# A change to a kernel

A Trainium2 kernel in Tile. Each change is traced through the code before it is run; then its result is given, and at the end why.

## The inputs

From the reference program:

~~~python
D_MODEL = 2048
BATCH = 1
SEQ = 2048
DEPTH = 1
N_MIXERS = 4
N_SWA = (DEPTH + 3) // N_MIXERS
N_RWKV = (DEPTH + 2) // N_MIXERS
N_MLSTM = (DEPTH + 1) // N_MIXERS
N_FOX = DEPTH // N_MIXERS
SWA_HEAD_DIM = 64
SWA_HEADS = D_MODEL // SWA_HEAD_DIM
SWA_KV_HEADS = SWA_HEADS // 8
SWA_GROUP = SWA_HEADS // SWA_KV_HEADS
SWA_WIDTH = SWA_HEADS * SWA_HEAD_DIM
SWA_KV_WIDTH = SWA_KV_HEADS * SWA_HEAD_DIM
SWA_IN = 2 * SWA_WIDTH + 2 * SWA_KV_WIDTH
SWA_WINDOW = 128
SWA_BLOCK = 128
REL_BUCKETS = 32
REL_MAX_DIST = 128
RWKV_HEAD_DIM = 64
RWKV_HEADS = D_MODEL // RWKV_HEAD_DIM
RWKV_DECAY_LORA = 96
RWKV_AAA_LORA = 96
RWKV_N_MIX = 6
MLSTM_HEADS = 8
MLSTM_V_DIM = D_MODEL // MLSTM_HEADS
MLSTM_QK_DIM = MLSTM_V_DIM // 2
MLSTM_QK_WIDTH = MLSTM_HEADS * MLSTM_QK_DIM
MLSTM_V_WIDTH = MLSTM_HEADS * MLSTM_V_DIM
MLSTM_IN = 2 * MLSTM_QK_WIDTH + 3 * MLSTM_V_WIDTH + 2 * MLSTM_HEADS
MLSTM_CHUNK = 128
FOX_HEAD_DIM = 64
FOX_HEADS = D_MODEL // FOX_HEAD_DIM
RMS_EPS = 1e-6
~~~

The reference program's inputs, by name, type and shape:

~~~text
x: float32 [1, 2048, 2048]
rel_bias: float32 [32, 32]
swa_norm: float32 [1, 2048]
swa_w_in: float32 [1, 2048, 4608]
swa_q_gain: float32 [1, 64]
swa_k_gain: float32 [1, 64]
swa_sinks: float32 [1, 32]
swa_w_out: float32 [1, 2048, 2048]
rwkv_norm: float32 [0, 2048]
rwkv_mix: float32 [0, 6, 2048]
rwkv_w_in: float32 [0, 4, 2048, 2048]
rwkv_w0: float32 [0, 2048]
rwkv_w_lora1: float32 [0, 2048, 96]
rwkv_w_lora2: float32 [0, 96, 2048]
rwkv_a0: float32 [0, 2048]
rwkv_a_lora1: float32 [0, 2048, 96]
rwkv_a_lora2: float32 [0, 96, 2048]
rwkv_k_k: float32 [0, 2048]
rwkv_k_a: float32 [0, 2048]
rwkv_r_k: float32 [0, 32, 64]
rwkv_gn_w: float32 [0, 2048]
rwkv_gn_b: float32 [0, 2048]
rwkv_w_out: float32 [0, 2048, 2048]
mlstm_norm: float32 [0, 2048]
mlstm_w_in: float32 [0, 2048, 8208]
mlstm_b_i: float32 [0, 8]
mlstm_b_f: float32 [0, 8]
mlstm_h_gain: float32 [0, 8, 256]
mlstm_w_out: float32 [0, 2048, 2048]
fox_norm: float32 [0, 2048]
fox_w_in: float32 [0, 2048, 8224]
fox_b_f: float32 [0, 32]
fox_q_gain: float32 [0, 64]
fox_k_gain: float32 [0, 64]
fox_w_out: float32 [0, 2048, 2048]
~~~

## The kernel

This version passes the check below.

~~~python
import math
from contextlib import ExitStack
import concourse.bass as bass
import concourse.tile as tile
from concourse import bass_utils, mybir
from concourse.masks import make_identity
from concourse._compat import with_exitstack
F32 = mybir.dt.float32
F32R = mybir.dt.float32r
I8 = mybir.dt.int8
AF = mybir.ActivationFunctionType
ALU = mybir.AluOpType
AX = mybir.AxisListType
P = 128
D = 2048
S = 2048
KT = D // P
HALF = 1024
NB = HALF // P
CH = 512
HEADS = 32
DH = 64
EPS = 1e-6
RAW = 4
NEG = -1e30
@with_exitstack
def swa_layer_kernel(ctx: ExitStack, tc: tile.TileContext, xT: bass.AP, x: bass.AP, w_in: bass.AP,
                     w_out: bass.AP, g_norm: bass.AP, q_gain: bass.AP, k_gain: bass.AP,
                     sinks: bass.AP, band: bass.AP, out: bass.AP):
    nc = tc.nc
    PSUM, DRAM = bass.MemoryType.PSUM, bass.MemoryType.DRAM
    const = ctx.enter_context(tc.tile_pool(name="const", bufs=1))
    big = ctx.enter_context(tc.tile_pool(name="big", bufs=2 * KT))
    st = ctx.enter_context(tc.tile_pool(name="st", bufs=2))
    evp = ctx.enter_context(tc.tile_pool(name="evp", bufs=4))
    at = ctx.enter_context(tc.tile_pool(name="at", bufs=2))
    dram = ctx.enter_context(tc.tile_pool(name="dram", bufs=1, space=DRAM))
    ps_acc = ctx.enter_context(tc.tile_pool(name="ps_acc", bufs=2, space=PSUM))
    ps_s = ctx.enter_context(tc.tile_pool(name="ps_s", bufs=1, space=PSUM))
    ps_t = ctx.enter_context(tc.tile_pool(name="ps_t", bufs=1, space=PSUM))
    ps_o = ctx.enter_context(tc.tile_pool(name="ps_o", bufs=1, space=PSUM))
    k_sp = [dram.tile([2, P, S], F32, name=f"k_sp{g}") for g in range(4)]
    v_sp = [dram.tile([S, P], F32, name=f"v_sp{g}") for g in range(4)]
    o_sp = [dram.tile([2, P, KT, P], F32, name=f"o_sp{t}") for t in range(S // P // 2)]
    r_sp = [dram.tile([NB, P], F32, name=f"r_sp{c}") for c in range(2)]
    ident = const.tile([P, P], F32, name="ident")
    make_identity(nc, ident)
    maskU = const.tile([P, P], I8, name="maskU")
    nc.gpsimd.memset(maskU, 1)
    nc.gpsimd.affine_select(out=maskU, in_=maskU, pattern=[[1, P]], compare_op=ALU.is_gt,
                            fill=0.0, base=0, channel_multiplier=-1)
    negt = const.tile([P, 1], F32, name="negt")
    nc.gpsimd.memset(negt, NEG)
    mhalf = const.tile([P, 16], F32, name="mhalf")
    nc.gpsimd.memset(mhalf, -0.5)
    gT = const.tile([P, KT], F32, name="gT")
    nc.sync.dma_start(out=gT, in_=g_norm)
    ones = const.tile([P, 1], F32, name="ones")
    nc.gpsimd.memset(ones, 1.0)
    msum = const.tile([P, NB, 4], F32, name="msum")
    eps_t = const.tile([P, S // P], F32, name="eps_t")
    rstd = const.tile([P, S // P], F32, name="rstd")
    zero = nc.gpsimd.to_reg(0.0)
    def load_big(kind, c, ks=range(KT), cuts=(0, HALF), xsq=None):
        hi, lo = [], []
        for k in ks:
            raw = st.tile([P, HALF], F32, tag="raw", name="raw", bufs=RAW)
            h = big.tile([P, HALF], F32R, tag="big", name="bigh")
            l = big.tile([P, HALF], F32R, tag="big", name="bigl")
            src = xT if kind == "x" else w_out
            for a, b in zip(cuts, cuts[1:]):
                nc.sync.dma_start(out=raw[:, a:b], in_=src[k * P:(k + 1) * P, c * HALF + a:c * HALF + b])
                if xsq:
                    square_sums(k, raw, a, b, xsq)
                if kind == "x":
                    nc.scalar.activation(out=h[:, a:b], in_=raw[:, a:b], func=AF.Copy, scale=gT[:, k:k + 1])
                    nc.vector.scalar_tensor_tensor(out=l[:, a:b], in0=raw[:, a:b], scalar=gT[:, k:k + 1],
                                                   in1=h[:, a:b].bitcast(F32), op0=ALU.mult, op1=ALU.subtract)
                else:
                    nc.scalar.copy(out=h[:, a:b], in_=raw[:, a:b])
                    nc.vector.tensor_tensor(out=l[:, a:b], in0=raw[:, a:b], in1=h[:, a:b].bitcast(F32), op=ALU.subtract)
            hi.append(h)
            lo.append(l)
        return hi, lo
    def load_stat(src, qs=range(2), cuts=(0, HALF)):
        parts = []
        for q in qs:
            raw = st.tile([P, HALF], F32, tag="raw", name="raw", bufs=RAW)
            for a, b in zip(cuts, cuts[1:]):
                nc.sync.dma_start(out=raw[:, a:b].rearrange("p (k c) -> p k c", c=P),
                                  in_=src[:, q * 8 + a // P:q * 8 + b // P, :])
            for n in range(2):
                h = st.tile([P, CH], F32R, tag="wh", name="wh", bufs=3)
                l = st.tile([P, CH], F32R, tag="wl", name="wl", bufs=3)
                for a, b in zip(cuts, cuts[1:]):
                    a, b = max(a - n * CH, 0), min(b - n * CH, CH)
                    if a < b:
                        r = raw[:, n * CH + a:n * CH + b]
                        nc.scalar.copy(out=h[:, a:b], in_=r)
                        nc.vector.tensor_tensor(out=l[:, a:b], in0=r, in1=h[:, a:b].bitcast(F32), op=ALU.subtract)
                parts.append((h, l))
        return parts
    def gemm(stat, res, acc=None, ks=range(KT)):
        if acc is None:
            acc = ps_acc.tile([P, HALF], F32, tag="acc", name="acc")
        for k in ks:
            h, l = stat[k // 4]
            cs = slice((k % 4) * P, (k % 4 + 1) * P)
            for n in range(2):
                nc.tensor.matmul(acc[:, n * CH:(n + 1) * CH], h[:, cs], res[0][k][:, n * CH:(n + 1) * CH],
                                 start=(k == 0), stop=False)
            for n in range(2):
                nc.tensor.matmul(acc[:, n * CH:(n + 1) * CH], h[:, cs], res[1][k][:, n * CH:(n + 1) * CH],
                                 start=False, stop=False)
            for n in range(2):
                nc.tensor.matmul(acc[:, n * CH:(n + 1) * CH], l[:, cs], res[0][k][:, n * CH:(n + 1) * CH],
                                 start=False, stop=(k == KT - 1))
        return acc
    def square_sums(k, raw, a, b, xsq):
        for i in range(a, b, CH):
            cs = slice(i, i + CH)
            if k == 0:
                nc.scalar.activation(out=xsq[i // CH], in_=raw[:, cs], func=AF.Square)
            else:
                sq = evp.tile([P, CH], F32, tag="ev", name="xq")
                nc.scalar.activation(out=sq, in_=raw[:, cs], func=AF.Square)
                nc.gpsimd.tensor_tensor(out=xsq[i // CH], in0=xsq[i // CH], in1=sq, op=ALU.add)
    def block_sums(b):
        for i in range(4):
            xs = evp.tile([P, CH], F32, tag="ev", name="xb")
            nc.sync.dma_start(out=xs, in_=x[b * P:(b + 1) * P, i * CH:(i + 1) * CH])
            nc.scalar.activation(out=xs, in_=xs, func=AF.Square, accum_out=msum[:, b % NB, i:i + 1])
    def stats(c, xsq=None):
        bs = slice(c * NB, (c + 1) * NB)
        ms = at.tile([P, NB], F32, tag="ms", name="ms")
        if xsq:
            ss = ps_t.tile([P, NB], F32, tag="t", name="xss")
            for b in range(NB):
                nc.tensor.matmul(ss[:, b:b + 1], xsq[b // 4][:, b % 4 * P:(b % 4 + 1) * P], ones, start=True, stop=True)
        else:
            ss = at.tile([P, NB], F32, tag="xss", name="xss", bufs=1)
            nc.vector.tensor_reduce(out=ss, in_=msum, op=ALU.add, axis=AX.X)
        nc.vector.tensor_scalar(out=ms, in0=ss, scalar1=1.0 / D, scalar2=EPS, op0=ALU.mult, op1=ALU.add)
        nc.vector.tensor_scalar(out=eps_t[:, bs], in0=ms, scalar1=EPS, scalar2=None, op0=ALU.mult)
        nc.gpsimd.tensor_tensor(out=rstd[:, bs], in0=ms, in1=mhalf[:, 0:NB], op=ALU.pow)
        tp = ps_o.tile([P, CH], F32, tag="o", name="tp")
        nc.tensor.transpose(out=tp[0:NB, 0:P], in_=rstd[:, bs], identity=ident)
        rr = at.tile([P, CH], F32, tag="lg", name="rr")
        nc.vector.tensor_copy(out=rr[0:NB, 0:P], in_=tp[0:NB, 0:P])
        nc.sync.dma_start(out=r_sp[c][:, :], in_=rr[0:NB, 0:P])
    def load_rb(c):
        rb = const.tile([P, HALF], F32, tag="rb", name=f"rb{c}")
        nc.sync.dma_start(out=rb, in_=r_sp[c].rearrange("b p -> (b p)").partition_broadcast(P))
        return rb
    def evac_q(acc, c):
        part = at.tile([P, 32], F32, tag="part", name="part", bufs=1)
        par2 = at.tile([P, 32], F32, tag="par2", name="par2", bufs=1)
        qs = []
        for n in range(2):
            a = acc[:, n * CH:(n + 1) * CH]
            qq = at.tile([P, 2, CH], F32R, tag="qq", name="qq", bufs=3)
            for h in range(2):
                hs, ls = slice(h * DH, (h + 1) * DH), slice((1 - h) * DH, (2 - h) * DH)
                nc.scalar.copy(out=qq[hs, h], in_=a[hs])
                nc.vector.tensor_tensor(out=qq[ls, h], in0=a[hs], in1=qq[hs, h].bitcast(F32), op=ALU.subtract)
            qs.append(qq)
            sq = evp.tile([P, CH], F32, tag="ev", name="sq")
            nc.scalar.activation(out=sq, in_=a, func=AF.Square)
            sqt = evp.tile([P, CH], F32, tag="ev", name="sqt")
            nc.vector.transpose(out=sqt, in_=sq)
            nc.vector.tensor_reduce(out=part[:, n * 16:(n + 1) * 16], in_=sqt.rearrange("p (j f) -> p j f", f=32),
                                    op=ALU.add, axis=AX.X)
        aq = at.tile([P, 2, NB], F32, tag="aq", name="aq", bufs=1)
        for h in range(2):
            r = slice(h * DH, h * DH + 32)
            nc.vector.tensor_copy(out=par2[r], in_=part[h * DH + 32:(h + 1) * DH])
            for j in range(4):
                nc.vector.tensor_tensor(out=aq[j * 32:(j + 1) * 32, h], in0=part[r].rearrange("p (b j) -> p b j", j=4)[:, :, j],
                                        in1=par2[r].rearrange("p (b j) -> p b j", j=4)[:, :, j], op=ALU.add)
        nc.vector.scalar_tensor_tensor(
            out=aq, in0=aq, scalar=1.0 / DH, in1=eps_t[:, c * NB:(c + 1) * NB].unsqueeze(1).broadcast_to([P, 2, NB]),
            op0=ALU.mult, op1=ALU.add)
        rq = at.tile([P, 2, NB], F32, tag="rq", name="rq", bufs=3)
        nc.gpsimd.tensor_tensor(out=rq.rearrange("p h b -> p (h b)"), in0=aq.rearrange("p h b -> p (h b)"),
                                in1=mhalf, op=ALU.pow)
        return qs, rq
    def scratch(acc, n):
        if all(acc is not a for a in accs):
            return acc[:, n * CH:(n + 1) * CH]
        pool, tag = ((ps_t, "t"), (ps_o, "o"))[n]
        return pool.tile([P, CH], F32, tag=tag, name="tr")
    def copy_out(acc):
        cs = [evp.tile([P, CH], F32, tag="ev", name="kv") for _ in range(2)]
        for n in range(2):
            nc.scalar.copy(out=cs[n], in_=acc[:, n * CH:(n + 1) * CH])
        return cs
    def evac_k(acc, c, pair, kcs):
        ts = []
        ak = at.tile([P, NB, 2], F32, tag="ak", name="ak", bufs=1)
        for n, kc in enumerate(kcs):
            t = scratch(acc, n)
            for j in range(4):
                nc.tensor.transpose(out=t[:, j * P:(j + 1) * P], in_=kc[:, j * P:(j + 1) * P], identity=ident)
            sq = evp.tile([P, CH], F32, tag="ev", name="ksq")
            nc.scalar.activation(out=sq, in_=t, func=AF.Square)
            nc.vector.tensor_reduce(out=ak[:, n * 4:(n + 1) * 4].rearrange("p b g -> p (b g)"),
                                    in_=sq.rearrange("p (a d) -> p a d", d=DH), op=ALU.add, axis=AX.X)
            ts.append(t)
        nc.vector.scalar_tensor_tensor(
            out=ak, in0=ak, scalar=1.0 / DH, in1=eps_t[:, c * NB:(c + 1) * NB].unsqueeze(2).broadcast_to([P, NB, 2]),
            op0=ALU.mult, op1=ALU.add)
        rk = at.tile([P, 2 * NB], F32, tag="rk", name="rk", bufs=1)
        nc.gpsimd.tensor_tensor(out=rk, in0=ak.rearrange("p b g -> p (b g)"), in1=mhalf, op=ALU.pow)
        for n, t in enumerate(ts):
            kn = evp.tile([P, CH], F32, tag="ev", name="kn")
            nc.vector.tensor_tensor(out=kn.rearrange("p (a d) -> p a d", d=DH), in0=t.rearrange("p (a d) -> p a d", d=DH),
                                    in1=rk[:, n * 8:(n + 1) * 8].unsqueeze(2).broadcast_to([P, 8, DH]), op=ALU.mult)
            for j in range(4):
                nc.tensor.transpose(out=t[:, j * P:(j + 1) * P], in_=kn[:, j * P:(j + 1) * P], identity=ident)
        for n, t in enumerate(ts):
            kh = evp.tile([P, CH], F32R, tag="ev", name="kh")
            nc.scalar.activation(out=kh, in_=t, func=AF.Copy, scale=gk)
            kl = evp.tile([P, CH], F32R, tag="ev", name="kl")
            nc.vector.scalar_tensor_tensor(out=kl, in0=t, scalar=gk, in1=kh.bitcast(F32), op0=ALU.mult, op1=ALU.subtract)
            cs = slice(c * HALF + n * CH, c * HALF + (n + 1) * CH)
            for g in range(2):
                gs = slice(g * DH, (g + 1) * DH)
                for i, src in enumerate((kh, kl)):
                    for r in range(2):
                        nc.sync.dma_start(out=k_sp[2 * pair + g][i, r * DH:(r + 1) * DH, cs], in_=src[gs].bitcast(F32))
    def evac_v(acc, c, pair, vcs):
        for n, vc in enumerate(vcs):
            t = scratch(acc, n)
            for j in range(4):
                nc.tensor.transpose(out=t[:, j * P:(j + 1) * P], in_=vc[:, j * P:(j + 1) * P], identity=ident)
            for m in range(2):
                vt = evp.tile([P, 2, 2, 2, DH], F32R, tag="ev", name="vhl")
                for j in range(2):
                    b = c * NB + n * 4 + m * 2 + j
                    tj = t[:, (m * 2 + j) * P:(m * 2 + j + 1) * P].rearrange("p (g d) -> p g d", d=DH)
                    nc.scalar.activation(out=vt[:, j, :, 0, :], in_=tj, func=AF.Copy, scale=rstd[:, b:b + 1])
                    nc.vector.scalar_tensor_tensor(out=vt[:, j, :, 1, :], in0=tj, scalar=rstd[:, b:b + 1],
                                                   in1=vt[:, j, :, 0, :].bitcast(F32), op0=ALU.mult, op1=ALU.subtract)
                t0 = c * HALF + n * CH + m * 2 * P
                for g in range(2):
                    nc.sync.dma_start(
                        out=v_sp[2 * pair + g][t0:t0 + 2 * P, :].rearrange("(j p) e -> p j e", p=P),
                        in_=vt[:, :, g].bitcast(F32).rearrange("p j s d -> p j (s d)"))
    def evac_g(acc, rb):
        gs = []
        for n in range(2):
            cs = slice(n * CH, (n + 1) * CH)
            h = evp.tile([P, CH], F32, tag="ev", name="gh")
            nc.vector.scalar_tensor_tensor(out=h, in0=acc[:, cs], scalar=0.5, in1=rb[:, cs], op0=ALU.mult, op1=ALU.mult)
            gt = at.tile([P, CH], F32, tag="gt", name="gt", bufs=3)
            nc.scalar.activation(out=gt, in_=h, func=AF.Tanh)
            nc.vector.scalar_tensor_tensor(out=gt, in0=gt, scalar=1.0, in1=h, op0=ALU.add, op1=ALU.mult)
            gs.append(gt)
        return gs
    def evac_out(acc, t, c):
        xs = st.tile([P, HALF], F32, tag="raw", name="xs", bufs=RAW)
        co = slice(c * HALF, (c + 1) * HALF)
        nc.sync.dma_start(out=xs, in_=x[t * P:(t + 1) * P, co])
        for n in range(2):
            cs = slice(n * CH, (n + 1) * CH)
            nc.vector.tensor_tensor(out=xs[:, cs], in0=acc[:, cs], in1=xs[:, cs], op=ALU.add)
        nc.sync.dma_start(out=out[t * P:(t + 1) * P, co], in_=xs)
    def load_bias(cb):
        bt = at.tile([P, 2, P], F32, tag="bias", name="bias")
        nc.sync.dma_start(out=bt, in_=band[cb])
        return bt
    def load_kv(g, c, n):
        kk = at.tile([P, 2, 5 * P], F32R, tag="kk", name="kk")
        vv = at.tile([P, 5, P], F32R, tag="vv", name="vv")
        j = c * NB + n * 4
        lo = 0 if j else 1
        ts = slice((j - 1 + lo) * P, (j + 4) * P)
        nc.sync.dma_start(out=kk[:, :, lo * P:].bitcast(F32), in_=k_sp[g][:, :, ts].rearrange("i p t -> p i t"))
        nc.sync.dma_start(out=vv[:, lo:].bitcast(F32), in_=v_sp[g][ts, :].rearrange("(b p) e -> p b e", p=P))
        return kk, vv
    def unit(cb, j, qq, rq, gt, kk, vv, bt):
        i0 = j % 4
        hs = slice(2 * cb, 2 * cb + 2)
        first = j == 0
        s = ps_s.tile([P, 2, 2, 2 * P], F32, tag="s", name="s")
        for b in range(2):
            lo = P if first and b == 0 else 0
            for h in range(2):
                for i in range(2):
                    nc.tensor.matmul(s[:, b, h, lo:], qq[:, h, (i0 + b) * P:(i0 + b + 1) * P],
                                     kk[:, i, (i0 + b) * P + lo:(i0 + b + 2) * P], start=(i == 0), stop=(i == 1))
        if first:
            mask = maskU.unsqueeze(1).broadcast_to([P, 2, P])
            nc.vector.copy_predicated(out=s[:, 0, :, P:], mask=mask, data=negt.unsqueeze(2).broadcast_to([P, 2, P]))
            nc.vector.copy_predicated(out=s[:, 1, :, P:], mask=mask, data=s[:, 1, :, 0:P])
        else:
            sf = s.rearrange("p b h k -> p (b h) k")
            nc.vector.copy_predicated(out=sf[:, :, P:], mask=maskU.unsqueeze(1).broadcast_to([P, 4, P]), data=sf[:, :, 0:P])
        lg = at.tile([P, 2, 2, P], F32, tag="lg", name="lg")
        for b in range(2):
            for h in range(2):
                r = rq[:, h, j % NB + b:j % NB + b + 1]
                nc.vector.scalar_tensor_tensor(out=lg[:, b, h], in0=s[:, b, h, P:], scalar=r, in1=bt[:, h, :],
                                               op0=ALU.mult, op1=ALU.add)
        lf = lg.rearrange("p b h k -> p (b h) k")
        mx = at.tile([P, 2, 2], F32, tag="mx", name="mx")
        nc.vector.tensor_reduce(out=mx.rearrange("p b h -> p (b h)"), in_=lf, op=ALU.max, axis=AX.X)
        nm = at.tile([P, 2, 2], F32, tag="nm", name="nm")
        nc.vector.scalar_tensor_tensor(out=nm, in0=mx, scalar=-1.0, in1=nsink[:, hs].unsqueeze(1).broadcast_to([P, 2, 2]),
                                       op0=ALU.mult, op1=ALU.min)
        es = at.tile([P, 2, 2], F32, tag="es", name="es")
        nc.vector.tensor_tensor(out=es, in0=nm, in1=sink[:, hs].unsqueeze(1).broadcast_to([P, 2, 2]), op=ALU.add)
        den = at.tile([P, 2, 2], F32, tag="den", name="den")
        for b in range(2):
            for h in range(2):
                nc.scalar.activation(out=lg[:, b, h], in_=lg[:, b, h], func=AF.Exp, bias=nm[:, b, h:h + 1],
                                     accum_out=den[:, b, h:h + 1])
        nc.scalar.activation(out=es, in_=es, func=AF.Exp)
        nc.vector.tensor_tensor(out=den, in0=den, in1=es, op=ALU.add)
        nc.vector.reciprocal(out=den, in_=den)
        nc.vector.tensor_tensor(out=lf, in0=lf, in1=den.rearrange("p b h -> p (b h)").unsqueeze(2).broadcast_to([P, 4, P]),
                                op=ALU.mult)
        t = ps_t.tile([P, 4, P], F32, tag="t", name="pt")
        for i in range(4):
            nc.tensor.transpose(out=t[:, i, :], in_=lf[:, i, :], identity=ident)
        ph = at.tile([P, 4, P], F32R, tag="ph", name="ph", bufs=1)
        nc.scalar.copy(out=ph, in_=t)
        pl = at.tile([P, 4, P], F32R, tag="pl", name="pl", bufs=1)
        nc.vector.tensor_tensor(out=pl, in0=t, in1=ph.bitcast(F32), op=ALU.subtract)
        cur, prev = [], []
        for n, src in (("php", ph), ("plp", pl)):
            dst = at.tile([P, 4, P], F32R, tag=n, name=n, bufs=1)
            nc.gpsimd.affine_select(out=dst, in_=src.bitcast(F32), pattern=[[0, 4], [-1, P]], compare_op=ALU.is_gt,
                                    fill=zero, base=0, channel_multiplier=1)
            nc.gpsimd.affine_select(out=src, in_=src.bitcast(F32), pattern=[[0, 4], [1, P]], compare_op=ALU.is_ge,
                                    fill=zero, base=0, channel_multiplier=-1)
            prev.append(dst)
            cur.append(src)
        o = ps_o.tile([P, 4, P], F32, tag="o", name="o")
        for b in range(2):
            terms = [] if first and b == 0 else [(vv[:, i0 + b, :], p) for p in prev]
            terms += [(vv[:, i0 + b + 1, :], p) for p in cur]
            for i, (v, p) in enumerate(terms):
                nc.tensor.matmul(o[:, 2 * b:2 * b + 2, :], v, p[:, 2 * b:2 * b + 2, :],
                                 start=(i == 0), stop=(i == len(terms) - 1))
        bot = at.tile([DH, 4, P], F32, tag="bot", name="bot", bufs=1)
        nc.scalar.copy(out=bot, in_=o[DH:P])
        og = at.tile([P, 2, P], F32, tag="og", name="og", bufs=1)
        for h in range(2):
            nc.vector.tensor_tensor(out=og[h * DH:(h + 1) * DH], in0=o[0:DH, h::2, :], in1=bot[:, h::2, :], op=ALU.add)
        nc.vector.tensor_tensor(out=og, in0=og, in1=gt[:, i0 * P:(i0 + 2) * P].rearrange("p (b q) -> p b q", b=2), op=ALU.mult)
        nc.sync.dma_start(out=o_sp[j // 2][:, :, cb, :].rearrange("b p q -> p b q"), in_=og)
    steps = []
    for c in range(2):
        for pair in range(2):
            steps += [("k", c, pair), ("v", c, pair)]
            for i in range(8):
                steps += [("g", c, pair * 8 + i), ("q", c, pair * 8 + i)]
    for c in range(2):
        steps += [("o", c, t) for t in range(S // P)]
    def stat_src(step):
        kind, c, i = step
        if kind == "o":
            return o_sp[i // 2][i % 2]
        return w_in[{"q": 0, "k": 16, "v": 18, "g": 20}[kind] + i]
    units = {}
    for n, (kind, c, i) in enumerate(steps):
        if kind == "q":
            for b in range(0, NB, 2):
                units.setdefault(n + 1 + b // 4, []).append((i, c * NB + b))
    def evacuate(step, acc, copies=None):
        kind, c, i = step
        if kind == "q":
            queries[i, c] = evac_q(acc, c)
        elif kind == "k":
            with tc.high_priority(offset=400):
                evac_k(acc, c, i, copies or copy_out(acc))
        elif kind == "v":
            evac_v(acc, c, i, copies or copy_out(acc))
        elif kind == "g":
            gates[i, c] = evac_g(acc, rb)
        else:
            evac_out(acc, i, c)
    queries, gates, bias, kv = {}, {}, {}, {}
    s0, s1 = stat_src(steps[0]), stat_src(steps[1])
    st0, st1, res = [], [], ([], [])
    accs = [ps_acc.tile([P, HALF], F32, tag="acc", name="acc") for _ in range(2)]
    xsq = [at.tile([P, CH], F32, tag="bias", name="xsq") for _ in range(2)]
    for q in range(2):
        st0 += load_stat(s0, [q], (0, HALF) if q else (0, 2 * P, HALF))
        for k in range(q * 8, q * 8 + 8):
            h, l = load_big("x", 0, [k], (0, HALF) if k else (0, CH, HALF), xsq)
            res[0].extend(h)
            res[1].extend(l)
            if k % 8 == 0:
                st1 += load_stat(s1, [q])
            gemm(st0, res, accs[0], [k])
            gemm(st1, res, accs[1], [k])
    stat = load_stat(stat_src(steps[2]))
    gk = const.tile([P, 1], F32, name="gk")
    gk2 = const.tile([P, 1], F32, name="gk2")
    for h in range(2):
        nc.sync.dma_start(out=gk[h * DH:(h + 1) * DH], in_=q_gain)
        nc.sync.dma_start(out=gk2[h * DH:(h + 1) * DH], in_=k_gain)
    nc.vector.scalar_tensor_tensor(out=gk, in0=gk, scalar=DH ** -0.5, in1=gk2, op0=ALU.mult, op1=ALU.mult)
    sink = const.tile([P, HEADS], F32, name="sink")
    nc.sync.dma_start(out=sink, in_=sinks.partition_broadcast(P))
    nsink = const.tile([P, HEADS], F32, name="nsink")
    nc.vector.tensor_scalar(out=nsink, in0=sink, scalar1=-1.0, scalar2=None, op0=ALU.mult)
    stats(0, xsq)
    rb = load_rb(0)
    copies = [copy_out(a) for a in accs]
    evacuate(steps[0], accs[0], copies[0])
    evacuate(steps[1], accs[1], copies[1])
    for n, step in enumerate(steps):
        if n < 2:
            continue
        nxt = load_stat(stat_src(steps[n + 1])) if n + 1 < len(steps) else None
        if 4 <= n < 4 + NB:
            block_sums(NB + n - 4)
        elif n == 4 + NB:
            stats(1)
        for cb, j in units.get(n, []):
            c, half = j // NB, j % NB // 4
            if (cb, c) not in bias:
                bias[cb, c] = load_bias(cb)
            if (cb // 4, c, half) not in kv:
                kv[cb // 4, c, half] = load_kv(cb // 4, c, half)
            qs, rq = queries[cb, c]
            unit(cb, j, qs[half], rq, gates[cb, c][half], *kv[cb // 4, c, half], bias[cb, c])
        acc = gemm(stat, res)
        if n + 1 < len(steps) and (steps[n + 1][0] == "o", steps[n + 1][1]) != (step[0] == "o", step[1]):
            with tc.high_priority(offset=300):
                res = load_big("w" if steps[n + 1][0] == "o" else "x", steps[n + 1][1])
        evacuate(step, acc)
        if n == 35:
            rb = load_rb(1)
        stat = nxt
def kernel(**inputs):
    import numpy as np
    import concourse.bacc as bacc
    from concourse.bass_utils import run_bass_kernel_spmd as run
    x = np.ascontiguousarray(np.asarray(inputs["x"])[0])
    dist = (np.arange(P)[:, None] - np.arange(P)[None, :]) % P
    far = 16 + (np.log(np.maximum(dist, 1).astype(np.float32) / 16) / math.log(8) * 16).astype(np.int32)
    bucket = np.where(dist < 16, dist, np.minimum(far, 31))
    arrays = {
        "xT": np.ascontiguousarray(x.T),
        "x": x,
        "w_in": np.ascontiguousarray(np.asarray(inputs["swa_w_in"])[0].reshape(KT, P, 36, P).transpose(2, 1, 0, 3)),
        "w_out": np.ascontiguousarray(np.asarray(inputs["swa_w_out"])[0]),
        "g_norm": np.ascontiguousarray(np.asarray(inputs["swa_norm"])[0].reshape(KT, P).T),
        "q_gain": np.ascontiguousarray(np.asarray(inputs["swa_q_gain"])[0].reshape(DH, 1)),
        "k_gain": np.ascontiguousarray(np.asarray(inputs["swa_k_gain"])[0].reshape(DH, 1)),
        "sinks": np.ascontiguousarray(np.asarray(inputs["swa_sinks"])[0]),
        "band": np.ascontiguousarray(np.asarray(inputs["rel_bias"])[bucket].reshape(P, P, 16, 2).transpose(2, 0, 3, 1)),
    }
    nc = bacc.Bacc("TRN2", target_bir_lowering=False, num_devices=1, dynamic_dma_scratch_size=1024)
    args = [nc.dram_tensor(n, a.shape, mybir.dt.from_np(a.dtype), kind="ExternalInput").ap() for n, a in arrays.items()]
    out = nc.dram_tensor("out", (S, D), F32, kind="ExternalOutput").ap()
    with tile.TileContext(nc, schedule_with_timeline_sim=True) as tc:
        swa_layer_kernel(tc, *args, out)
    r = run(nc, [arrays], core_ids=[0])
    return r.results[0]["out"].reshape(1, S, D)
~~~

## The check

Each version is built for the chip and then run in the instruction-level simulator with its race detector on. The run must end, and the outputs must be finite and agree with the reference within bounds. A version can fail by a data race, a semaphore race, a deadlock, NaN or inf, wrong values, a read of memory that it has not written, or a refusal by the build. The simulator fills memory that was never written with NaN and refuses most reads of bytes that still belong to an earlier tile. Tile gives a tile its slot at its first write; tiles of one tag take their slots in the order in which the code first writes them, while other ready work may be reordered; a deadlock over slots is found when the kernel is built.

## Change 1, to the kernel above

~~~diff
--- before.py
+++ after.py
@@ -54,7 +54,7 @@
     mhalf = const.tile([P, 16], F32, name="mhalf")
     nc.gpsimd.memset(mhalf, -0.5)
     gT = const.tile([P, KT], F32, name="gT")
-    nc.sync.dma_start(out=gT, in_=g_norm)
+    nc.scalar.dma_start(out=gT, in_=g_norm)
     ones = const.tile([P, 1], F32, name="ones")
     nc.gpsimd.memset(ones, 1.0)
     msum = const.tile([P, NB, 4], F32, name="msum")
@@ -100,19 +100,19 @@
                         nc.vector.tensor_tensor(out=l[:, a:b], in0=r, in1=h[:, a:b].bitcast(F32), op=ALU.subtract)
                 parts.append((h, l))
         return parts
-    def gemm(stat, res, acc=None, ks=range(KT)):
+    def gemm(stat, res, acc=None, ks=range(KT), halves=((0, 1),)):
         if acc is None:
             acc = ps_acc.tile([P, HALF], F32, tag="acc", name="acc")
-        for k in ks:
+        for ns, k in ((ns, k) for ns in halves for k in ks):
             h, l = stat[k // 4]
             cs = slice((k % 4) * P, (k % 4 + 1) * P)
-            for n in range(2):
+            for n in ns:
                 nc.tensor.matmul(acc[:, n * CH:(n + 1) * CH], h[:, cs], res[0][k][:, n * CH:(n + 1) * CH],
                                  start=(k == 0), stop=False)
-            for n in range(2):
+            for n in ns:
                 nc.tensor.matmul(acc[:, n * CH:(n + 1) * CH], h[:, cs], res[1][k][:, n * CH:(n + 1) * CH],
                                  start=False, stop=False)
-            for n in range(2):
+            for n in ns:
                 nc.tensor.matmul(acc[:, n * CH:(n + 1) * CH], l[:, cs], res[0][k][:, n * CH:(n + 1) * CH],
                                  start=False, stop=(k == KT - 1))
         return acc
@@ -257,14 +257,17 @@
             nc.vector.scalar_tensor_tensor(out=gt, in0=gt, scalar=1.0, in1=h, op0=ALU.add, op1=ALU.mult)
             gs.append(gt)
         return gs
-    def evac_out(acc, t, c):
+    def evac_out(acc, t, c, last):
         xs = st.tile([P, HALF], F32, tag="raw", name="xs", bufs=RAW)
         co = slice(c * HALF, (c + 1) * HALF)
         nc.sync.dma_start(out=xs, in_=x[t * P:(t + 1) * P, co])
         for n in range(2):
             cs = slice(n * CH, (n + 1) * CH)
             nc.vector.tensor_tensor(out=xs[:, cs], in0=acc[:, cs], in1=xs[:, cs], op=ALU.add)
-        nc.sync.dma_start(out=out[t * P:(t + 1) * P, co], in_=xs)
+            if last:
+                nc.sync.dma_start(out=out[t * P:(t + 1) * P, c * HALF + n * CH:c * HALF + (n + 1) * CH], in_=xs[:, cs])
+        if not last:
+            nc.sync.dma_start(out=out[t * P:(t + 1) * P, co], in_=xs)
     def load_bias(cb):
         bt = at.tile([P, 2, P], F32, tag="bias", name="bias")
         nc.sync.dma_start(out=bt, in_=band[cb])
@@ -380,14 +383,14 @@
         elif kind == "g":
             gates[i, c] = evac_g(acc, rb)
         else:
-            evac_out(acc, i, c)
+            evac_out(acc, i, c, step is steps[-1])
     queries, gates, bias, kv = {}, {}, {}, {}
     s0, s1 = stat_src(steps[0]), stat_src(steps[1])
     st0, st1, res = [], [], ([], [])
     accs = [ps_acc.tile([P, HALF], F32, tag="acc", name="acc") for _ in range(2)]
     xsq = [at.tile([P, CH], F32, tag="bias", name="xsq") for _ in range(2)]
     for q in range(2):
-        st0 += load_stat(s0, [q], (0, HALF) if q else (0, 2 * P, HALF))
+        st0 += load_stat(s0, [q], (0, HALF) if q else (0, P, CH, HALF))
         for k in range(q * 8, q * 8 + 8):
             h, l = load_big("x", 0, [k], (0, HALF) if k else (0, CH, HALF), xsq)
             res[0].extend(h)
@@ -428,7 +431,7 @@
                 kv[cb // 4, c, half] = load_kv(cb // 4, c, half)
             qs, rq = queries[cb, c]
             unit(cb, j, qs[half], rq, gates[cb, c][half], *kv[cb // 4, c, half], bias[cb, c])
-        acc = gemm(stat, res)
+        acc = gemm(stat, res, halves=((0, 1),) if nxt else ((0,), (1,)))
         if n + 1 < len(steps) and (steps[n + 1][0] == "o", steps[n + 1][1]) != (step[0] == "o", step[1]):
             with tc.high_priority(offset=300):
                 res = load_big("w" if steps[n + 1][0] == "o" else "x", steps[n + 1][1])
~~~

### Trace

1. The hunks, in order.
- a. The load of `gT` ([128, 16] fp32, pool `const`) moves from `nc.sync` to `nc.scalar`.
- b. `gemm` gains `halves`; the loops run over `(ns, k)` pairs and `n in ns`. It touches `acc` (tag "acc", two PSUM banks) and the `start`/`stop` flags.
- c. `evac_out` gains `last`; the last step stores `xs` (tag "raw") to `out` in two DMAs.
- d. `evacuate` passes `step is steps[-1]`.
- e. The first `load_stat` gets cuts `(0, P, CH, HALF)` in place of `(0, 2 * P, HALF)`; tags "raw", "wh", "wl".
- f. The main-loop `gemm` gets `halves=((0,), (1,))` when `nxt` is falsy.

2. Hunk a. Is the DMA legal on this queue? The Trainium skill, "DMA: Bandwidth & Descriptors", states that a DMA issued from ACT is hardware-generated like one from SP, and that casts and accumulates need GpSimd. `g_norm` and `gT` are both fp32 [128, 16], a plain copy. The readers are `scale=gT[:, k:k + 1]` on ScalarE and `scalar=gT[:, k:k + 1]` on VectorE. Sharing the ScalarE queue gives no completion order, but the kernel has no hand-written semaphore, and Tile derives the waits from the write to `gT` and these reads. The DMA waits only on its own slot in `const`, so it cannot hold up ScalarE in a cycle. Its neighbours there are the `nc.scalar.copy` calls of `load_stat`, which do not touch `gT`.

3. Hunk b, the default. With `halves=((0, 1),)` the generator yields `((0,1), k)` for each `k` in `ks`, and `for n in ns` gives n = 0, 1. The prologue calls `gemm(st0, res, accs[0], [k])` positionally, so `ks=[k]` and `halves` keeps its default. The inner names of the generator expression are its own scope; `ks` and `halves` resolve in `gemm`. The matmul sequence equals the old one.

4. Hunk f, which steps split? `steps` has 2 × 2 × (2 + 16) = 72 entries plus 2 × 16 = 32, so 104. `nxt` is a list of 4 pairs (truthy) for n ≤ 102 and `None` at n = 103, step `("o", 1, 15)`. Only that call splits.

5. The split call by hand. `acc` is [128, 1024] fp32, 4096 bytes a partition; `CH` = 512 fp32 = 2048 bytes, so n = 0 is one bank (A) and n = 1 the next (B).
- ns = (0,), k = 0: `start=True` into A, then two accumulating matmuls.
- ns = (0,), k = 7: three accumulating matmuls, `stat[1]`, `cs` = 384:512.
- ns = (0,), k = 15: `stat[3]`, third matmul `stop=True`.
- ns = (1,), k = 0: `start=True` into B; k = 15 stops it.

Does the later start in B wipe the sum in A? The Trainium skill, "PSUM — Partial Sum Buffer", states that a first matmul clears the written-bits of only the bank holding its output, and leaves data alone. A is complete and untouched. Each bank receives 48 matmuls in the same k order as before, so the sums are identical.

6. Can VectorE now read A while TensorE writes B? `in0=acc[:, cs]` with n = 0 depends on the matmuls into columns 0:512 and may run during the second pass. The same page measured different banks running clean. The read with n = 1 depends on the writes to B, and Tile serialises same-bank pairs of two engines within a tensor. No collision forms.

7. Slots of "wh"/"wl": the split pass reads `stat[0..3]` twice, so all four tiles must stay live until the second pass. The tiles are allocated by `st.tile([P, CH], F32R, tag="wh", name="wh", bufs=3)`, and `load_stat` with `qs=range(2)` makes 2 × 2 = 4 of each tag. Four tiles meet three slots, so this needs a full trace.

8. The old order at any main-loop step. Call the tiles W0..W3. W0, W1, W2 take the three slots as the previous step's tiles release. W3 needs a slot at its first write, `nc.scalar.copy(out=h[:, a:b], in_=r)`. W0 is read only at k = 0..3, so after those matmuls it is released, W3 takes its slot, and k = 12..15 proceed. Three slots suffice because each tile is read in one run of four k.

9. The new order at n = 103. W0's readers are k = 0..3 with ns = (0,) and again k = 0..3 with ns = (1,). W1's second use is k = 4..7 of pass two, W2's is k = 8..11 of pass two. Pass one reaches k = 12 and reads `stat[12 // 4]` = W3, which has no slot while W0..W2 are held. In program order on TensorE, W0's release lies behind the matmul that needs W3.

10. Is this a true cycle, or can reordering break it? Other ready work may be reordered. The data dependencies: pass two's k = 0 matmul writes B (columns 512:1024), reads W0 and `res[0][0][:, 512:1024]`. It overlaps nothing that pass one writes if dependencies go by bank or region. Then the scheduler, blocked at pass one k = 12, finds pass two k = 0..3 ready, issues them, releases W0, writes W3, and continues. Step 9's cycle holds only if the written order on TensorE is binding, or if writes to one tile `acc` are chained regardless of region. Step 9 is therefore not yet a certain failure. The tracking code is not printed. Tile's dependencies on PSUM are bank-level, and the scheduler is a priority heap over ready instructions that allocates slots from a free pool. Under that rule the ready set at the block is not empty: B's chain needs only W0, already written. The same holds for "wl". The raw tile for q = 1 stays held until W3 is written; `xs` of the last step and the raw tiles share 4 slots, with at most the q = 1 raw, the previous `xs` and the last `xs` live, so no second cycle arises.

11. Hunk e by hand, q = 0. DMAs: (0,128) reads `src[:, 0:1]`, (128,512) `src[:, 1:4]`, (512,1024) `src[:, 4:8]`; shapes [128,1,128], [128,3,128], [128,4,128] match `raw`. n = 0: ranges (0,128), (128,512), and (512,512) skipped. n = 1: (0,−384) and (0,0) skipped, (0,512) kept, reading `raw[:, 512:1024]`. Every column of `h` and `l` is written once before `gemm` reads it.

12. Hunks c and d. `enumerate(steps)` yields the list's own objects, so the identity test is true only at n = 103. There t = 15, c = 1: rows 1920:2048, columns 1024:1536 and 1536:2048, disjoint and covering `co`. Each store reads `xs[:, cs]` after the `tensor_tensor` that writes it. Other steps keep the single store.

13. Weighing. Hunks a, c, d and e close on their own lines. The one open hazard is four weight tiles on `bufs=3` with a second pass. It becomes a build-time deadlock if TensorE order or the writes to `acc` are chained. It dissolves if the matmuls into `acc[:, n * CH:(n + 1) * CH]` with n = 1 count as ready work, which bank-level dependencies and reordering of ready work indicate: `start=(k == 0)` opens B independently of A. The riskiest access is the read of `stat[3]` at k = 12 of pass one, closed by that independence. The forecast is a pass, with deadlock as the clear alternative.

Verdict before the run: it passes the check (chance of passing: 62 in 100).

### Result

The version deadlocked.

~~~text
DeadlockException: Deadlock detected!
Tile wh_22654 (needed by I-22656, InstTensorCopy from kernel.py::99) is waiting for a slot of tag 'wh' (without tag= or offset=, a tile's tag is its name) of pool 'st' (bufs=3); all of that tag's slots are held by wh_22640, wh_22644, wh_22650.
If the tiles on a line above must be live at the same time, raise bufs= for their tag or give some of them another tag.
  line 464, in kernel: with tile.TileContext(nc, schedule_with_timeline_sim=True) as tc:
~~~

## Trying a fix

Step 9 found this: `wh_22654` is W3, and `wh_22640`, `wh_22644`, `wh_22650` are W0 to W2, held for pass two by `halves`. The last load needs a fourth home for both tags. `bufs=4` would add 4096 bytes a partition; idle "ev" slots add none.

~~~diff
--- before.py
+++ after.py
@@ -83,5 +83,5 @@
             lo.append(l)
         return hi, lo
-    def load_stat(src, qs=range(2), cuts=(0, HALF)):
+    def load_stat(src, qs=range(2), cuts=(0, HALF), spare=False):
         parts = []
         for q in qs:
@@ -91,6 +91,10 @@
                                   in_=src[:, q * 8 + a // P:q * 8 + b // P, :])
             for n in range(2):
-                h = st.tile([P, CH], F32R, tag="wh", name="wh", bufs=3)
-                l = st.tile([P, CH], F32R, tag="wl", name="wl", bufs=3)
+                if spare and q == 1 and n == 1:
+                    h = evp.tile([P, CH], F32R, tag="ev", name="wh3")
+                    l = evp.tile([P, CH], F32R, tag="ev", name="wl3")
+                else:
+                    h = st.tile([P, CH], F32R, tag="wh", name="wh", bufs=3)
+                    l = st.tile([P, CH], F32R, tag="wl", name="wl", bufs=3)
                 for a, b in zip(cuts, cuts[1:]):
                     a, b = max(a - n * CH, 0), min(b - n * CH, CH)
@@ -419,5 +423,5 @@
         if n < 2:
             continue
-        nxt = load_stat(stat_src(steps[n + 1])) if n + 1 < len(steps) else None
+        nxt = load_stat(stat_src(steps[n + 1]), spare=n + 2 == len(steps)) if n + 1 < len(steps) else None
         if 4 <= n < 4 + NB:
             block_sums(NB + n - 4)
~~~

At n = 102 the load for step 103 puts W3's two halves in "ev", so each of "wh" and "wl" holds three tiles through both passes. The "ev" tag has four 2048-byte slots, already carries F32R tiles, and its last earlier users belong to step 71, so two slots are free and SBUF does not grow. Output steps allocate no "ev" tile. The remaining risk is a fault behind the deadlock in the split stores or bank-separated reads; their regions are disjoint. Chance of passing: 91 in 100.

The patched version passed the check.

The run confirms that a fourth home for the last step's `stat[3]` ends the deadlock while both passes of the split stay; the patched version was not run on a chip. The patch cures the fault and adds no slots. It gives up no part of the change, but it ties the last load to "ev", which output steps leave idle. "wl" is mended alike. No run tested the store hunks alone.

## Why change 1 failed

Tiles of one tag that must be live together cannot outnumber `bufs`; the message itself says to raise `bufs=` or to give some of them another tag. Nothing in the printed rules promises that a later matmul is moved ahead of one that waits for a tile.

Before the change, the same four tiles fitted three slots because `stat[0]` was finished at k = 3, before `stat[3]` was needed.

On a chip. The build stops while the instructions are being ordered, so no program exists and nothing reaches a chip.

The trace in hindsight. Step 9 had the fault: "W0's release lies behind the matmul that needs W3." Step 10 withdrew it: "the scheduler, blocked at pass one k = 12, finds pass two k = 0..3 ready, issues them, releases W0". That assumed Tile would hoist 12 matmuls (4 values of k × 3) past a blocked matmul on the same engine. "May be reordered" permits such a move and does not promise it, and the build did not make it. Step 10 itself noted that the tracking code is not printed, yet step 13 rested the pass on it: "closed by that independence".

Written order called for a forecast of a deadlock. "The same holds for "wl"" falls with step 10. The counts in steps 4, 5 and 11 recount correctly, and the patched version keeps every hunk of the change, the split included.

To carry over. When a change splits a loop into several passes over tiles of one tag, count the tiles that must be live together in written order against `bufs`. If they exceed it, and the last reads of the tiles that hold the slots lie behind the matmul that needs the next tile and are by matmuls into the same accumulator tile, expect a slot deadlock at build, and do not count on the scheduler hoisting those later matmuls.
